# A change to a kernel

A Trainium2 kernel in raw Bass. Each change is traced through the code before it is run; then its result is given, and at the end why.

## The inputs

From the reference program:

~~~python
D_MODEL = 1024
BATCH = 1
SEQ = 512
DEPTH = 2
GRID_W = 64
CTX_LEN = 256
HEAD_DIM = 64
ATTN_DIM = D_MODEL // 2
N_Q_HEADS = ATTN_DIM // HEAD_DIM
N_KV_HEADS = N_Q_HEADS // 4
Q_PER_KV = N_Q_HEADS // N_KV_HEADS
KV_DIM = N_KV_HEADS * HEAD_DIM
GMLP_DIM = D_MODEL - ATTN_DIM
GMLP_GROUP_DIM = 128
N_GMLP_GROUPS = GMLP_DIM // GMLP_GROUP_DIM
CHUNK = 128
MIX_DIM = ATTN_DIM + GMLP_DIM
IN_DIM = ATTN_DIM + 2 * KV_DIM + 2 * GMLP_DIM
FF_DIM = 4 * D_MODEL
Q_BLOCK = 128
ROPE_THETA = 10000.0
EPS = 1e-6
N_MOD = 6
D_MIX = 1024
MLA_HEADS = 6
MLA_Q_RANK = 256
MLA_KV_RANK = 128
MLA_NOPE = 64
MLA_ROPE = 32
MLA_V = 64
POOL_WINDOWS = (2, 4, 8, 16)
POOL_GROUP = 64
POOL_WIDTH = POOL_GROUP * len(POOL_WINDOWS)
FOX_HEADS = 6
FOX_HEAD_DIM = 64
FOX_GATE_BIAS_INIT = 2.0
BLOCK_Q = 128
D_FF = 2816
IN_Q_A = MLA_Q_RANK
IN_KV_A = MLA_KV_RANK
IN_K_ROPE = MLA_ROPE
IN_POOL = POOL_WIDTH
IN_FOX_QKV = 3 * FOX_HEADS * FOX_HEAD_DIM
IN_FOX_F = FOX_HEADS
_drawn_inputs = setup_inputs
def setup_inputs(seed=0):
    out = dict(first_inputs(seed))
    for name, value in second_inputs(seed + 1).items():
        if name != "x":
            out[name + "_2"] = value
    return out
def setup_inputs(seed=0):
    import zlib
    import numpy as np
    out = dict(_drawn_inputs(seed))
    spreads = {}
    factors = {'ctx': 3.222,
     'norm1_g': 4.04,
     'q_norm_g': 8.0,
     'k_norm_g': 8.0,
     'gmlp_norm_g': 6.942,
     'b_spatial': 7.113,
     'norm2_g': 2.79,
     'ffn1_norm_2': 8.0,
     'mix_norm_2': 7.382,
     'q_a_norm_2': 8.0,
     'kv_a_norm_2': 21.626,
     'pool_scale_2': 8.0,
     'ffn2_norm_2': 8.0,
     'final_norm_2': 7.877}
    for name, (base, spread) in spreads.items():
        noise = np.random.default_rng([zlib.crc32(name.encode()), seed]).standard_normal(out[name].shape)
        drawn = base * np.exp(spread * noise) if base else spread * noise
        out[name] = __import__('jax').numpy.asarray(drawn.astype(out[name].dtype))
    for name, factor in factors.items():
        out[name] = (out[name] * factor).astype(out[name].dtype)
    return out
~~~

## The kernel

This version passes the check below. Parts that the changes do not touch are left out, as marked.

~~~python
import math
import numpy as np
import concourse.bass as bass
from concourse import mybir
F32 = mybir.dt.float32
F32R = mybir.dt.float32r
ALU = mybir.AluOpType
ACT = mybir.ActivationFunctionType
AX = mybir.AxisListType
P = 128
D = 1024
KD = D // P
T = 512
C = 256
TT = T // P
CT = C // P
EPS = 1e-6
L = 2
# ... lines 19 to 71 left out
        for half in range(2):
# ... lines 73 to 79 left out
def build_program(nc, a, out):
    from contextlib import ExitStack
    ctx = ExitStack()
    with ctx:
        slab = ctx.enter_context(nc.sbuf_tensor("slab", [P, 53120], F32))
        at = [nc.sbuf_base - 53120 * 4]
        def place(name, shape, dt=F32, offset=None):
            size = 4 * int(np.prod(shape[1:]))
            where = at[0] if offset is None else offset
            t = nc.alloc_sbuf_tensor_at(name, shape, dt, offset=where)
            if offset is None:
                at[0] += -(-size // 32) * 32
                assert at[0] <= base0 + 53120 * 4, name
            return t
# ... lines 94 to 109 left out
        scr = place("scr", [P, 12288], F32, mid0)
# ... lines 111 to 130 left out
        mv = place("mv", [P, 12, 2])
# ... lines 132 to 137 stand in the diff
        ident_r = place("ident_r", [P, P], F32R)
# ... lines 139 to 146 left out
        ident = konst[:, K_IDENT:K_IDENT + P]
        def bank(b, n=BANK):
            return ps[:, b * BANK:b * BANK + n]
        def zt(i, s="lat"):
            if s == "lat":
                return z[:, i * T:(i + 1) * T]
            return z[:, 14 * T + i * C:14 * T + (i + 1) * C]
        X = {"lat": x_lat, "ctx": x_ctx}
        HH = {"lat": hh_lat, "ctx": hh_ctx}
        HL = {"lat": hl_lat, "ctx": hl_ctx}
# ... lines 157 to 163 stand in the diff
                 "fox_vt fox_vc fox_a fox_e fox_c c_hi c_lo c_rows sel_done o_zero r_const bd_zero pool_s pool_m pool_y pool_t pool_hi pool_lo "
# ... lines 165 to 169 left out
        S = {n: ctx.enter_context(nc.semaphore(n)) for n in names + dma_names}
# ... lines 171 to 189 left out
            def at(self, name, k):
                return self.base[name] + k
        def add_norm(sets, a_col, b_col, to_h=True, block2=False):
# ... lines 193 to 200 left out
        for l in range(L):
            both = ("lat", "ctx")
            more = both if l < L - 1 else ("lat",)
# ... lines 204 to 207 left out
            def gate(i, l=l):
# ... lines 209 to 215 stand in the diff
                nq = W[s] // P
                keys = C + T if s == "lat" else C
# ... lines 218 to 220 left out
                Stage("attention", dict(s_ready=U, s_max=U, p_exp=U, p_inv=U, p_norm=U, p_turned=groups, q_his=n_prep, q_los=n_prep,
                                        pt_act=groups // 2, pt_dve=groups // 2, pv_done=U, ao_copied=8,
                                        ao_hi=4, ao_lo=4, gm_hi=4 * len(more) * (s == "lat"), gm_lo=4 * len(more) * (s == "lat")),
                      first=True, s=s, l=l, nq=nq, heads=8, qk=heads_qk, last_keys=s == more[-1],
# ... lines 225 to 235 left out
        lat = ("lat",)
        for l in range(L):
            def half(s, m):
# ... lines 239 to 271 left out
        add_norm(lat, col(R_FIN), no_shift, to_h=False, block2=True)
# ... lines 273 to 288 left out
        def feed(st, blocks, per_chunk):
            first = len(feed_pieces)
            feed_ends[id(st)] = range(len(feed_blocks), len(feed_blocks) + len(blocks))
            for l, b in blocks:
                for k0 in range(0, KD, 2):
                    feed_pieces.append((len(feed_blocks), k0))
                feed_blocks.append((l, b))
            for c, n in enumerate(per_chunk):
                feed_of[id(st), c] = range(first, first + n)
                first += n
            assert first == len(feed_pieces)
# ... lines 300 to 306 stand in the diff
                feed(st, [(0, 10), (0, 11)], [1] * 8)
            elif st.kind in ("linear_sqrelu", "linear_r") and st.l == 0 and later and st.spec.get("src", "w_ff2") == "w_ff2":
                feed(st, [later.pop(0), later.pop(0)], [1] * 8)
        assert not later and len(feed_blocks) == 20
        def feeds(st):
            return id(st) in feed_ends
# ... lines 313 to 328 left out
        def mod_slot(n):
            at0 = scr[:, 2048 + n * 4096:6144 + n * 4096] if n < 2 else z[:, 6656:10752]
            return at0.rearrange("p (k m) -> p k m", k=KD)
# ... lines 332 to 338 stand in the diff
        k_rs = {"lat": scr[:, 5888:6400], "ctx": scr[:, 6400:6656]}
# ... lines 340 to 346 stand in the diff
        def g_bank(g, s):
# ... lines 348 to 363 stand in the diff
        wkv_b = scr[:, 11392:12160].rearrange("p (a h f) -> p a h f", a=2, h=MLA_H)
        mla_kt = [scr[:, 1920 + 512 * i:2432 + 512 * i] for i in range(6)]
# ... lines 366 to 375 left out
        def att_p(st, u, n):
            if st.first:
                return scr[:, (7424, 8192, 3584)[u % 3]:(7424, 8192, 3584)[u % 3] + n]
            return (scr[:, 8064:8576], scr[:, 8576:9088], zt(0), zt(1))[u % 4][:, 0:n]
# ... lines 380 to 385 stand in the diff
        norm_rs = {"lat": scr[:, 0:512], "ctx": scr[:, 512:768]}
        norm_tmp = [scr[:, 768 + 512 * i:1280 + 512 * i] for i in range(2)]
# ... lines 388 to 413 left out
            return sum(on_act(st, j) == act for j in range(i))
# ... lines 415 to 421 stand in the diff
        def prepares(st, u):
# ... lines 423 to 447 left out
        def k_part(s):
            return k_all[:, C:C + T] if s == "lat" else k_all[:, 0:C]
# ... lines 450 to 462 left out
        with nc.Block() as block:
# ... lines 464 to 620 left out
            def _(pe):
# ... lines 622 to 671 left out
                def column_sums(n, b):
                    pe.wait_ge(S["macc"], n + 1)
                    l, blk = feed_blocks[n]
                    for m in range(4):
                        for c in range(conds_of(l, blk)):
                            mm = nc.tensor.matmul(bank(b)[:, 2 * m + c:2 * m + c + 1], feed_acc(n, c)[:, m * P:(m + 1) * P],
                                                  one_col[:], start=True, stop=True)
                    mm.then_inc(S["msum"], 1)
# ... lines 680 to 689 left out
                for st in stages:
# ... lines 691 to 742 left out
                    elif st.kind == "linear_z":
                        def free(c, s):
                            pe.wait_ge(S["z_taken"], c + (st.at("z_taken", 0) + s - 1))
# ... lines 746 to 752 left out
                        def g_turn(j):
                            for i, s, t in g_tiles(j, st.more):
                                mm = nc.tensor.transpose(g_bank(i, s)[:, t * P:(t + 1) * P], zt(10 + i, s)[:, t * P:(t + 1) * P], ident)
                            mm.then_inc(S["g_turned"], 1)
                        def g_mix(j):
                            pe.wait_ge(S["g_hat"], st.at("g_hat", j + 1))
                            for i, s, t in g_tiles(j, st.more):
                                mm = nc.tensor.matmul(g_bank(i, s)[:, t * P:(t + 1) * P], zt(10 + i, s)[:, t * P:(t + 1) * P],
                                                      ws_t[:, i, :], start=True, stop=True)
                            mm.then_inc(S["g_mixed"], 1)
# ... lines 763 to 774 stand in the diff
                            if name == "lat":
# ... lines 776 to 781 left out
                            if c == 2:
                                pe.wait_ge(S["z_taken"], st.at("z_taken", 2))
                                for s, b in (("lat", 2), ("ctx", 3)):
# ... lines 785 to 838 stand in the diff
                            pe.wait_ge(S["h_lo"], st.at("h_lo", k + 1 - KD))
# ... lines 840 to 850 left out
                        def fox_values(j):
                            pe.wait_ge(S["z_taken"], st.at("z_taken", 7 + j))
# ... lines 853 to 920 left out
                    elif st.kind == "linear_glu":
# ... lines 922 to 924 left out
                        first = st.group == 0
                        run_linear(st, free, up_banks, {"lat": st.x}, inputs="h_lo" if first else None, sums=first)
                    elif st.kind == "linear_r":
                        if st.group is None:
                            pe.wait_ge(S["ao_lo"], st.at("ao_lo", 0))
                            if "w_out" == st.src:
                                pe.wait_ge(S["gm_lo"], st.at("gm_lo", 0))
# ... lines 932 to 938 left out
# ... lines 939 to 947 stand in the diff
# ... lines 948 to 957 left out
                        def scores(u):
                            hd, qt = unit(st, u)
                            n = n_keys(st, qt)
                            if u >= s_depth(st):
# ... lines 962 to 970 stand in the diff
                                    pe.wait_ge(S["k_los"], st.qk.at("k_los", 2 + 2 * (hd // 4)))
# ... lines 972 to 1007 left out
                        def values(v):
                            hd, qt = unit(st, v)
                            done = sum(w <= v for w, _ in groups)
                            for act in (True, False):
                                n = "pt_act" if act else "pt_dve"
                                if copies(st, done, act):
# ... lines 1014 to 1020 stand in the diff
# ... lines 1021 to 1050 left out
            def _(act):
                def split(g, slot, kt, width=None):
# ... lines 1053 to 1057 left out
                    turn = turns(g, slot)
                    act.wait_ge(w_loaded[slot], turn)
# ... lines 1060 to 1063 left out
                def root(dst, src):
                    return nc.scalar.activation(dst, src, ACT.Sqrt, bias=eps_col[:, 0:1])
                def deferred_root(st):
                    use_table(ACT.Sqrt)
                    act.wait_ge(S["sum_ready"], st.at("sum_ready", 1))
                    root(rstd2, bank(4)).then_inc(S["root_ready"], 1)
# ... lines 1070 to 1077 left out
                def prepare(qk, s, hd):
# ... lines 1079 to 1085 stand in the diff
                    for x, hi, lo in split2_of(hd):
                        hi_copy(hi, x).then_inc(S["q_his"], 1)
# ... lines 1088 to 1103 left out
                for st in stages:
                    if st.kind == "setup":
# ... lines 1106 to 1114 left out
                        for i in range(2 * (TT + CT)):
                            act.wait_ge(S["x_turned"], i + 1)
                            t, k0 = i // 2, 4 * (i % 2)
                            dst = x_lat[:, k0:k0 + 4, t * P:(t + 1) * P] if t < TT else \
# ... lines 1119 to 1135 left out
                    elif st.kind == "linear_z2":
                        deferred_root(st)
                        mx = st.mixer
                        for c in range(st.chunks):
# ... lines 1140 to 1175 left out
                            if c in (10, 11, 12):
                                j = c - 10
                                act.wait_ge(S["fox_vt"], mx.at("fox_vt", j + 1))
                                nc.scalar.activation(zt(11 + j), bank(4), ACT.Copy).then_inc(S["fox_vc"], 1)
# ... lines 1180 to 1185 left out
                    elif st.kind == "linear_z":
                        up_banks = {"lat": 0, "ctx": 4}
                        def hat(j):
                            act.wait_ge(S["g_rs"], st.at("g_rs", j + 1))
                            for n, (g, s, t) in enumerate(g_tiles(j, st.more)):
                                o = nc.scalar.activation(zt(10 + g, s)[:, t * P:(t + 1) * P], g_bank(g, s)[:, t * P:(t + 1) * P],
                                                         ACT.Identity, bias=gmu[:, n, :], scale=grs[:, n, :])
                            o.then_inc(S["g_hat"], 1)
                        def g_root(j):
                            n = len(g_tiles(j, st.more))
                            act.wait_ge(S["g_var"], st.at("g_var", j + 1))
                            nc.scalar.activation(grs[:, 0:n, :], grs[:, 0:n, :], ACT.Sqrt).then_inc(S["g_root"], 1)
# ... lines 1198 to 1212 stand in the diff
                            for name in sets:
                                b = bank(up_banks[name] + c % 2, W[name])
                                if t < 4:
                                    o = nc.scalar.activation(zt(t, name), b, ACT.Identity, scale=pc[:, R_QK + st.l:R_QK + st.l + 1])
# ... lines 1217 to 1248 stand in the diff
                                split(c + (st.chunk0 + 2 + s), s, nkt)
# ... lines 1250 to 1253 left out
                    elif st.kind == "linear_sqrelu":
                        def pair(c, nkt):
                            for s in range(2):
# ... lines 1257 to 1264 left out
                                for name in st.sets:
                                    dst = m1h_lat if name == "lat" else m1h_ctx
# ... lines 1267 to 1285 left out
                    elif st.kind == "attention":
# ... lines 1287 to 1289 left out
                        for u in range(U + lag(st) + 3):
# ... lines 1291 to 1297 left out
                            if u < U:
                                n = n_keys(st, unit(st, u)[1])
                                act.wait_ge(S["s_max"], st.at("s_max", u + 1))
                                if u > lag(st):
                                    done = sum(v < u - lag(st) for v, _ in groups)
# ... lines 1303 to 1315 stand in the diff
                                    act.wait_ge(S["pool_t"], st.mixer.at("pool_t", j + 1))
# ... lines 1317 to 1329 left out
            def _(dve):
                chain = [0]
                def link(ins):
                    chain[0] += 1
                    ins.then_inc(S["dve_chain"], 1)
                    dve.wait_ge(S["dve_chain"], chain[0])
# ... lines 1336 to 1390 left out
                def prepare(n, s, hd):
                    q, hi, lo = q_rows(s, hd)
                    dve.wait_ge(S["q_his"], n)
                    low(lo, q, hi).then_inc(S["q_los"], 1)
# ... lines 1395 to 1403 left out
                def lower_k(qk, kv):
                    own = slice(64 * kv, 64 * kv + 64)
                    dve.wait_ge(S["k_his"], qk.at("k_his", 2 * kv + 2))
                    for half in range(2):
                        low(k_lo[kv][64 * half:64 * half + 64, :], k_all[own, :], k_hi[own, kv, :]
                            ).then_inc(S["k_los"], 1)
                for st in stages:
# ... lines 1411 to 1433 left out
                                link(nc.vector.tensor_tensor(sq_tmp["ctx"], x_ctx[:, m, :], x_ctx[:, m, :], ALU.mult))
                                o = nc.vector.tensor_tensor(sq_sum["ctx"], sq_sum["ctx"], sq_tmp["ctx"], ALU.add)
                            else:
                                o = nc.vector.tensor_tensor(sq_sum["ctx"], x_ctx[:, 0, :], x_ctx[:, 0, :], ALU.mult)
# ... lines 1438 to 1444 left out
                    elif st.kind == "norm":
# ... lines 1446 to 1467 left out
                        for i, (m, s) in enumerate(items):
# ... lines 1469 to 1475 left out
                            else:
                                nc.vector.scalar_tensor_tensor(X[s][:, m, :], X[s][:, m, :], st.a_col(s, m),
                                                               rstd2, ALU.mult, ALU.mult).then_inc(S["y_ready"], 1)
                        if st.to_h:
                            lower(len(items) - 1)
                    elif st.kind == "linear_z":
                        add_biases()
                        def g_stats(j, first, last):
                            tiles = g_tiles(j, st.more)
                            for n in range(first, last):
                                g, s, t = tiles[n]
                                o = nc.vector.bn_stats(stats[:, n, :], g_bank(g, s)[:, t * P:(t + 1) * P])
                            link(o)
                            for n in range(first, last):
                                o = nc.vector.bn_aggr(mv[:, n, :], stats[:, n, :])
                            link(o)
                            if last == len(tiles):
                                nc.vector.tensor_scalar(grs[:, 0:last, :], mv[:, 0:last, 1:2], EPS, None, ALU.add
                                                        ).then_inc(S["g_var"], 1)
                        def g_rstd(j):
                            n = len(g_tiles(j, st.more))
                            dve.wait_ge(S["g_root"], st.at("g_root", j + 1))
# ... lines 1498 to 1506 stand in the diff
                                    o = nc.vector.scalar_tensor_tensor(
                                        zt(10 + g, s).rearrange("p (t c) -> p t c", t=nt),
# ... lines 1509 to 1519 stand in the diff
                            link(nc.vector.tensor_tensor(rope_tmp, bank(7), rope[:, 1, :], ALU.mult))
                            link(nc.vector.tensor_tensor(zt(i), zt(i), rope[:, 0, :], ALU.mult))
                            nc.vector.tensor_tensor(dst, zt(i), rope_tmp, ALU.add).then_inc(S["q_fin"], 1)
                        def modulation_done(n, b):
                            if feeds(st):
                                due.append((feed_ends[id(st)][n], b))
                                add_biases()
                        half = len(g_tiles(0, st.more)) // 2
# ... lines 1528 to 1580 stand in the diff
                        u2 = z[:, 3 * T:5 * T].rearrange("p (j t) -> p j t", j=2)
# ... lines 1582 to 1611 left out
                                    nc.vector.tensor_tensor(zt(t), bank(c % 2), rstd2, ALU.mult).then_inc(S["z_taken"], 1)
# ... lines 1613 to 1718 left out
                    elif st.kind == "linear_glu":
                        if st.group == 0:
                            deferred_rstd(st)
                        def pair(i, nkt):
# ... lines 1723 to 1733 left out
                            nc.vector.tensor_tensor(glu_t, glu_up, glu_silu, ALU.mult).then_inc(S["t_ready"], 1)
# ... lines 1735 to 1739 left out
                    elif st.kind == "attention":
# ... lines 1741 to 1748 left out
                        for u in range(U + lag(st) + 3):
                            if u < U:
# ... lines 1751 to 1763 stand in the diff
                                dve.wait_ge(S["p_exp"], st.at("p_exp", u))
                                nc.vector.reciprocal(rinv[:, i:i + 1], rsum[:, i:i + 1]).then_inc(S["p_inv"], 1)
# ... lines 1766 to 1771 left out
                            if st.first and u >= 4 and u % 2 == 0 and u // 2 - 1 <= len(st.gm):
                                s2, g = st.gm[u // 2 - 2]
                                dve.wait_ge(S["gm_hi"], st.at("gm_hi", u // 2 - 1))
                                low(HL[s2][:, 4 + g, :], zt(6 + g, s2), HH[s2][:, 4 + g, :]).then_inc(S["gm_lo"], 1)
# ... lines 1776 to 1793 left out
            def _(pool):
                chain = [0]
                def link(ins):
                    chain[0] += 1
                    ins.then_inc(S["pool_chain"], 1)
                    pool.wait_ge(S["pool_chain"], chain[0])
# ... lines 1800 to 1885 left out
~~~

## The check

Each version is built for the chip and then run in the instruction-level simulator with its race detector on. The run must end, and the outputs must be finite and agree with the reference within bounds. A version can fail by a data race, a semaphore race, a deadlock, NaN or inf, wrong values, a read of memory that it has not written, or a refusal by the build. The simulator fills memory that was never written with NaN and refuses most reads of bytes that still belong to an earlier tile. The race detector takes semaphore waits and drains, with what follows from them, as order. Queue order serves between TensorE's matmuls and transposes, except in the row-tile case below; on another engine it does not order a compute instruction's write after an earlier compute instruction's read, whatever the distance. It also counts as data races, when nothing orders them, two engines on one PSUM bank and 32-partition quadrant, reads included; two matmuls from different row tiles of one tiling mode into one bank and quadrant; and two Pool instructions in which different Q7 cores both read or both write the same 16 partitions, the cores being counted from each operand's start partition. A wait on an engine's compute instruction covers its earlier compute instructions. Most reads of SBUF or PSUM bytes last written under another tensor's name are refused, padding included.

## Change 1, to the kernel above

~~~diff
--- before.py
+++ after.py
@@ -132,6 +132,7 @@
         grs = place("grs", [P, 12, 1])
         gmu = place("gmu", [P, 12, 1])
         rq = place("rq", [P, 6, 8])
+        nrq = place("nrq", [P, 6, 8])
         nmax = place("nmax", [P, 4])
         rsum = place("rsum", [P, 4])
         rinv = place("rinv", [P, 4])
@@ -157,7 +158,7 @@
         W = {"lat": T, "ctx": C}
         names = ("w_hi w_lo chunk_done z_taken gate_taken up_taken silu_ready relu_ready t_ready mid_hi mid_lo r_taken "
                  "sq_done sumsq sum_ready root_ready rstd_ready norm_t h_hi h_lo "
-                 "warm_zero mod_used mod_taken mod_turned mod_added fd_free macc msum madd ws_turned ws_copied g_turned g_var g_root g_rs g_hat g_mixed gm_t gm_hi gm_lo "
+                 "warm_zero mod_used mod_taken mod_turned mod_added fd_free macc msum madd ws_turned ws_copied g_turned g_var g_root g_rs g_hat g_mixed g_out gm_t gm_hi gm_lo "
                  "k_ms k_root k_rs k_n q_ms q_root q_rs q_rot q_fin k_his k_los q_his q_los v_turned v_copied "
                  "s_ready s_max p_exp p_inv p_norm p_turned pt_act pt_dve pv_done ao_copied ao_hi ao_lo "
                  "mla_sq mla_ms mla_root mla_n mla_q mla_qc mla_kr mla_qf mla_k mla_kc mla_v mla_vc "
@@ -209,7 +210,7 @@
                 return lambda s, m: modv[:, l, bass.ds(24 * i + 16 + m, 1), 0 if s == "lat" else 1]
             add_norm(both, a_col(0), b_col(0))
             Stage("linear_z", dict(z_taken=14, ws_turned=1, ws_copied=1, g_turned=2, g_var=2, g_root=2, g_rs=2, g_hat=2, g_mixed=2,
-                                   gm_t=4, ws_loaded=80, k_ms=1, k_root=1, k_rs=1, k_n=2, q_ms=2, q_root=2, q_rs=2, q_rot=5, q_fin=5,
+                                   g_out=2, gm_t=4, ws_loaded=80, k_ms=1, k_root=1, k_rs=1, k_n=2, q_ms=1, q_root=1, q_rs=1, q_rot=5, q_fin=5,
                                    k_his=4, k_los=4, q_his=1, q_los=1, v_turned=1, v_copied=1), 14, w="w_in", l=l, sets=both, more=more)
             heads_qk = stages[-1]
             for s in more[::-1]:
@@ -300,7 +301,7 @@
         later = [(1, b) for b in range(12)]
         for st in stages:
             if st.kind == "linear_z" and st.l == 0:
-                feed(st, [(0, 4), (0, 5), (0, 6), (0, 7)], [2 if c in (3, 5, 7, 9) else 1 for c in range(12)])
+                feed(st, [(0, 4), (0, 5), (0, 6), (0, 7)], [2 if c in (1, 2, 3, 4) else 1 for c in range(12)])
             elif st.kind == "linear_r" and st.src == "w_out" and st.l == 0:
                 feed(st, [(0, 8), (0, 9)], [1] * 8)
             elif st.kind == "linear_sqrelu" and st.l == 0 and st.group == 0:
@@ -332,7 +333,7 @@
         mod_rows = scr[0:2, 10240:12288]
         def mod_cols(l, b):
             return modv[:, l, 4 * b:4 * b + 4, :]
-        Z1_TILES = (4, 5, 10, 11, 12, 13, 6, 7, 8, 9, 0, 1, 2, 3)
+        Z1_TILES = (4, 5, 10, 11, 12, 13, 0, 1, 2, 3, 6, 7, 8, 9)
         ws_raw = scr[:, 7424:7936].rearrange("p (g q) -> p g q", g=4)
         ws_t = scr[:, 7936:8448].rearrange("p (g q) -> p g q", g=4)
         ws_bias = scr[:, 8448:8960].rearrange("p (g q) -> p g q", g=4)
@@ -340,7 +341,7 @@
         rope_tmp = zt(5)
         def squares(t, s):
             if t in (2, 3):
-                return zt(8 + t, s)
+                return zt(6 + t, s)
             if s == "lat":
                 return scr[:, 9472:9984] if t == 1 else scr[:, 8960:9472]
             return scr[:, 256:512] if t == 1 else scr[:, 0:256]
@@ -348,16 +349,13 @@
             return bank((2, 6)[g % 2]) if s == "lat" else ps[:, 3 * BANK + C * (g % 2):3 * BANK + C * (g % 2) + C]
         def g_tiles(j, sets):
             return [(2 * j + i, s, t) for i in range(2) for s in sets for t in range(W[s] // P)]
-        def q_sums(b, sets, i0, i1):
+        def q_sums(sets):
             nt = TT + CT * ("ctx" in sets)
-            return bank(b)[:, 0:8 * nt].rearrange("p (t h) -> p t h", h=8)[:, :, 2 * i0:2 * i1]
-        def q_scales(sets, i0, i1):
-            nt = TT + CT * ("ctx" in sets)
-            return rq[:, 0:nt, 2 * i0:2 * i1]
+            return bank(2)[:, 0:8 * nt].rearrange("p (t h) -> p t h", h=8), rq[:, 0:nt, :], nrq[:, 0:nt, :]
         def q_scale(st, u):
             hd, qt = unit(st, u)
             t = qt + (TT if st.s == "ctx" else 0)
-            return rq[:, t, hd:hd + 1]
+            return rq[:, t, hd:hd + 1], nrq[:, t, hd:hd + 1]
         k_all = scr[:, 5120:5888]
         v_all = scr[:, 6656:7424].rearrange("p (t f) -> p t f", t=6)
         wq_b = scr[:, 0:1536].rearrange("p (k h m) -> p k h m", k=2, h=MLA_H)
@@ -380,6 +378,7 @@
         def att_pt(st, u, c0, c1):
             p0 = (8960 + 768 * (u % 3)) if st.first else 9088 + 512 * (u % 3)
             return scr[:, p0 + c0:p0 + c1]
+        att_junk = scr[:, 11264:12032]
         def att_out(st, n):
             p0 = 0 if st.first else 11136
             return scr[:, p0:p0 + n]
@@ -415,7 +414,7 @@
         def lag(st):
             return 2 if st.first else 3
         def s_slot(st, u, n):
-            b = 2 * (u % 2) if st.first else u % 4
+            b = 2 - 2 * (u % 2) if st.first else u % 4
             return ps[:, b * BANK:b * BANK + n]
         def s_depth(st):
             return 2 if st.first else 4
@@ -763,12 +762,12 @@
                         def rotate(i):
                             nc.tensor.matmul(bank(7), konst[:, K_ROT64:K_ROT64 + P], zt(i), start=True, stop=True
                                              ).then_inc(S["q_rot"], 1)
-                        def q_squares(b, i0, i1):
+                        def q_squares():
                             for s in st.more:
                                 for t in range(W[s] // P):
-                                    for i in range(i0, i1):
+                                    for i in range(4):
                                         c0 = 8 * (t + TT * (s == "ctx")) + 2 * i
-                                        mm = nc.tensor.matmul(bank(b)[:, c0:c0 + 2], squares(i, s)[:, t * P:(t + 1) * P],
+                                        mm = nc.tensor.matmul(bank(2)[:, c0:c0 + 2], squares(i, s)[:, t * P:(t + 1) * P],
                                                               konst[:, K_AVG64:K_AVG64 + P:HD], start=True, stop=True)
                             mm.then_inc(S["q_ms"], 1)
                         for c, name in [(0, "lat"), (1, "lat"), (0, "ctx"), (1, "ctx")] + [(c, s) for c in range(2, 14) for s in st.more]:
@@ -785,54 +784,52 @@
                                     mm = nc.tensor.matmul(bank(b, W[s]), konst[:, K_AVG64:K_AVG64 + P], squares(4, s),
                                                           start=True, stop=True)
                                 mm.then_inc(S["k_ms"], 1)
-                                for s, b in (("lat", 6), ("ctx", 7)):
+                                for s in ("lat", "ctx"):
                                     for t in range(W[s] // P):
-                                        mm = nc.tensor.transpose(bank(b)[:, t * P:(t + 1) * P], zt(5, s)[:, t * P:(t + 1) * P], ident)
+                                        dst = bank(6)[:, t * P:(t + 1) * P] if s == "lat" else bank(3)[:, C + t * P:C + (t + 1) * P]
+                                        mm = nc.tensor.transpose(dst, zt(5, s)[:, t * P:(t + 1) * P], ident)
                                 mm.then_inc(S["v_turned"], 1)
+                            if c == 3 and feeds(st):
+                                column_sums(0, 7)
                             if c == 4:
                                 pe.wait_ge(S["k_root"], st.at("k_root", 1))
                                 pe.wait_ge(S["v_copied"], st.at("v_copied", 1))
+                                g_turn(0)
+                            if c == 5:
+                                if feeds(st):
+                                    pe.wait_ge(S["madd"], 2)
                                 pe.wait_ge(S["ws_loaded"], st.at("ws_loaded", 80))
                                 for g in range(4):
-                                    mm = nc.tensor.transpose(bank(2)[:, g * P:(g + 1) * P], ws_raw[:, g, :], ident)
+                                    mm = nc.tensor.transpose(bank(7)[:, g * P:(g + 1) * P], ws_raw[:, g, :], ident)
                                 mm.then_inc(S["ws_turned"], 1)
+                            if c == 6 and feeds(st):
+                                pe.wait_ge(S["ws_copied"], st.at("ws_copied", 1))
+                                column_sums(1, 7)
+                            if c == 7:
+                                pe.wait_ge(S["ws_copied"], st.at("ws_copied", 1))
+                                g_mix(0)
                                 if feeds(st):
-                                    column_sums(0, 7)
-                            if c == 5:
-                                pe.wait_ge(S["ws_copied"], st.at("ws_copied", 1))
-                                g_turn(0)
-                                if feeds(st):
-                                    pe.wait_ge(S["madd"], 2)
+                                    pe.wait_ge(S["madd"], 3)
                                 pe.wait_ge(S["k_n"], st.at("k_n", 2))
                                 rotate(4)
-                            if c == 6 and feeds(st):
-                                pe.wait_ge(S["q_fin"], st.at("q_fin", 1))
-                                column_sums(1, 7)
                             if c == 8:
-                                g_mix(0)
-                            if c == 9:
-                                pe.wait_ge(S["gm_t"], st.at("gm_t", 2))
+                                pe.wait_ge(S["g_out"], st.at("g_out", 1))
                                 g_turn(1)
+                            if c == 10:
+                                g_mix(1)
+                            if c in (8, 10, 11, 12):
+                                i = (8, 10, 11, 12).index(c)
+                                pe.wait_ge(S["z_taken"], st.at("z_taken", 7 + i))
+                                pe.wait_ge(S["q_fin"], st.at("q_fin", 1 + i))
+                                rotate(i)
+                            if c == 11:
+                                pe.wait_ge(S["g_out"], st.at("g_out", 2))
+                                pe.wait_ge(S["z_taken"], st.at("z_taken", 10))
+                                q_squares()
                                 if feeds(st):
-                                    pe.wait_ge(S["madd"], 3)
-                                    column_sums(2, 7)
-                            if c in (11, 12, 13):
-                                if c == 12:
-                                    g_mix(1)
-                                if c == 11 and feeds(st):
-                                    pe.wait_ge(S["madd"], 4)
-                                pe.wait_ge(S["z_taken"], st.at("z_taken", c))
-                                pe.wait_ge(S["q_fin"], st.at("q_fin", c - 10))
-                                rotate(c - 11)
-                            if c == 13:
-                                pe.wait_ge(S["gm_t"], st.at("gm_t", 4))
-                                q_squares(2, 0, 3)
-                        if feeds(st):
-                            column_sums(3, 3)
-                        pe.wait_ge(S["z_taken"], st.at("z_taken", 14))
-                        pe.wait_ge(S["q_fin"], st.at("q_fin", 4))
-                        rotate(3)
-                        q_squares(6, 3, 4)
+                                    column_sums(2, 6)
+                            if c == 12 and feeds(st):
+                                column_sums(3, 3)
                     elif st.kind == "linear_z2":
                         mx = st.mixer
                         def h_ready(k):
@@ -939,9 +936,10 @@
                         sums_of(st, (2, 6), "r_taken")
                     elif st.kind == "attention":
                         if st.first:
-                            pe.wait_ge(S["z_taken"], st.at("z_taken", 0))
-                            pe.wait_ge(S["gm_t"], st.at("gm_t", 0))
+                            pe.wait_ge(S["q_root"], st.at("q_root", 0))
                             pe.wait_ge(S["v_copied"], st.at("v_copied", 0))
+                            if st.l == 0:
+                                pe.wait_ge(S["madd"], 5)
                         else:
                             pe.wait_ge(S["r_const"], 4)
                             pe.wait_ge(S["z_taken"], st.at("z_taken", 0))
@@ -962,9 +960,7 @@
                                 pe.wait_ge(S["p_exp"], st.at("p_exp", u + 1 - s_depth(st)))
                             dst = s_slot(st, u, n)
                             if st.first and u == 1:
-                                pe.wait_ge(S["q_root"], st.at("q_root", -1))
-                                if st.l == 0:
-                                    pe.wait_ge(S["madd"], 5)
+                                pe.wait_ge(S["z_taken"], st.at("z_taken", 0))
                             if st.first:
                                 if qt == 0:
                                     pe.wait_ge(S["q_los"], st.at("q_los", hd))
@@ -1014,7 +1010,6 @@
                                     pe.wait_ge(S[n], st.at(n, copies(st, done, act)))
                             if st.first and v == 0:
                                 pe.wait_ge(S["q_fin"], st.at("q_fin", 0))
-                                pe.wait_ge(S["q_root"], st.at("q_root", 0))
                             if qt == 0 and hd >= 2:
                                 pe.wait_ge(S["ao_copied"], st.at("ao_copied", hd - 1))
                             nk = n_keys(st, qt) // P
@@ -1079,7 +1074,7 @@
                     if s == "lat":
                         act.wait_ge(S["q_fin"], qk.at("q_fin", 2 + hd // 2))
                     else:
-                        act.wait_ge(S["z_taken"], qk.at("z_taken", 11 + hd // 2))
+                        act.wait_ge(S["z_taken"], qk.at("z_taken", 7 + hd // 2))
                     q, hi, lo = q_rows(s, hd)
                     hi_copy(hi, q).then_inc(S["q_his"], 1)
                 def prepare2(st, hd):
@@ -1198,15 +1193,14 @@
                         for c in range(st.chunks):
                             split(st.chunk0 + c + 2, c % 2, KD if c < 12 else next_kt(st))
                             if c == 3:
-                                act.wait_ge(S["k_ms"], st.at("k_ms", 1))
+                                act.wait_ge(S["v_turned"], st.at("v_turned", 1))
                                 root(k_rs["lat"], bank(2))
                                 root(k_rs["ctx"], bank(3, C)).then_inc(S["k_root"], 1)
-                                act.wait_ge(S["v_turned"], st.at("v_turned", 1))
                                 nc.scalar.activation(v_all[:, 2:6, :].rearrange("p t f -> p (t f)"), bank(6), ACT.Copy)
-                                nc.scalar.activation(v_all[:, 0:2, :].rearrange("p t f -> p (t f)"), bank(7, C), ACT.Copy
+                                nc.scalar.activation(v_all[:, 0:2, :].rearrange("p t f -> p (t f)"), bank(3)[:, C:2 * C], ACT.Copy
                                                      ).then_inc(S["v_copied"], 1)
-                            if c in (7, 11):
-                                g_root((c - 7) // 4)
+                            if c in (6, 9):
+                                g_root((c - 6) // 3)
                             act.wait_ge(S["chunk_done"], st.chunk0 + c + 1)
                             t = Z1_TILES[c]
                             sets = st.sets if c < 2 else st.more
@@ -1217,32 +1211,29 @@
                                 else:
                                     o = nc.scalar.activation(zt(t, name), b, ACT.Gelu_apprx_tanh if t >= 6 else ACT.Copy)
                             if t <= 4:
-                                if t == 2:
-                                    act.wait_ge(S["gm_t"], st.at("gm_t", 1))
-                                if t == 3:
-                                    act.wait_ge(S["gm_t"], st.at("gm_t", 2))
                                 for name in sets:
                                     o = nc.scalar.activation(squares(t, name), bank(up_banks[name] + c % 2, W[name]), ACT.Square)
                             o.then_inc(S["z_taken"], 1)
-                            if c == 4:
+                            if c == 5:
                                 act.wait_ge(S["ws_turned"], st.at("ws_turned", 1))
-                                nc.scalar.activation(ws_t.rearrange("p g q -> p (g q)"), bank(2), ACT.Copy
+                                nc.scalar.activation(ws_t.rearrange("p g q -> p (g q)"), bank(7), ACT.Copy
                                                      ).then_inc(S["ws_copied"], 1)
-                            if c in (7, 11):
-                                hat((c - 7) // 4)
-                            if c in (8, 9):
-                                kv = c - 8
+                            if c in (6, 9):
+                                hat((c - 6) // 3)
+                            if c in (8, 10):
+                                kv = (c - 8) // 2
                                 act.wait_ge(S["q_fin"], st.at("q_fin", 1))
                                 for half in range(2):
                                     hi_copy(k_hi[64 * half:64 * half + 64, kv, :], k_all[64 * kv:64 * kv + 64, :]
                                             ).then_inc(S["k_his"], 1)
-                            if c == 13:
+                            if c == 11:
+                                act.wait_ge(S["q_ms"], st.at("q_ms", 1))
+                                sums, scales, _ = q_sums(st.more)
+                                root(scales, sums).then_inc(S["q_root"], 1)
+                            if c == 12:
                                 if feeds(st):
                                     act.wait_ge(S["fd_free"], 16)
                                 prepare(st, "ctx" if "ctx" in st.more else "lat", 0)
-                        for i0, i1, b in ((0, 3, 2), (3, 4, 6)):
-                            act.wait_ge(S["q_ms"], st.at("q_ms", 1 + i0 // 3))
-                            root(q_scales(st.more, i0, i1), q_sums(b, st.more, i0, i1)).then_inc(S["q_root"], 1)
                     elif st.kind == "linear_r":
                         def pair(c, nkt):
                             for s in range(2):
@@ -1303,13 +1294,14 @@
                                     act.wait_ge(S["p_turned"], st.at("p_turned", done))
                                 i = u % (lag(st) + 1)
                                 nc.scalar.activation(att_p(st, u, n), s_slot(st, u, n), ACT.Exp, bias=nmax[:, i:i + 1],
-                                                     scale=q_scale(st, u) if st.first else 1.0,
+                                                     scale=q_scale(st, u)[0] if st.first else 1.0,
                                                      accum_out=rsum[:, i:i + 1]).then_inc(S["p_exp"], 1)
                             v = u - lag(st) - 3
                             if 0 <= v < U - 1 and unit(st, v)[1] == st.nq - 1:
                                 take_out(st, unit(st, v)[0])
                             if st.first and u >= 3 and u % 2 and u // 2 <= len(st.gm):
                                 s2, g = st.gm[u // 2 - 1]
+                                act.wait_ge(S["gm_t"], st.qk.at("gm_t", g + 1))
                                 hi_copy(HH[s2][:, 4 + g, :], zt(6 + g, s2)).then_inc(S["gm_hi"], 1)
                             if not st.first and u == 6:
                                 for j in range(2):
@@ -1498,9 +1490,8 @@
                             link(nc.vector.reciprocal(grs[:, 0:n, :], grs[:, 0:n, :]))
                             nc.vector.scalar_tensor_tensor(gmu[:, 0:n, :], mv[:, 0:n, 0:1], -1.0, grs[:, 0:n, :], ALU.mult, ALU.mult
                                                            ).then_inc(S["g_rs"], 1)
-                        def gated(j):
+                        def mixed_out(j):
                             dve.wait_ge(S["g_mixed"], st.at("g_mixed", j + 1))
-                            dve.wait_ge(S["z_taken"], st.at("z_taken", 8 + 2 * j))
                             for g in (2 * j, 2 * j + 1):
                                 for s in st.more:
                                     nt = W[s] // P
@@ -1509,11 +1500,15 @@
                                         g_bank(g, s).rearrange("p (t c) -> p t c", t=nt),
                                         pc[:, R_GM + 4 * st.l + g:R_GM + 4 * st.l + g + 1],
                                         ws_bias[:, g:g + 1, :].to_broadcast([P, nt, P]), ALU.mult, ALU.add)
-                                link(o)
-                                for s in st.more:
-                                    o = nc.vector.tensor_tensor(zt(6 + g, s), zt(10 + g, s), zt(6 + g, s), ALU.mult)
-                                o.then_inc(S["gm_t"], 1)
-                        def turn(i, n, dst):
+                            o.then_inc(S["g_out"], 1)
+                        def gate_up(g, st=st):
+                            dve.wait_ge(S["g_out"], st.at("g_out", 1 + g // 2))
+                            dve.wait_ge(S["z_taken"], st.at("z_taken", 11 + g))
+                            for s in st.more:
+                                o = nc.vector.tensor_tensor(zt(6 + g, s), zt(10 + g, s), zt(6 + g, s), ALU.mult)
+                            o.then_inc(S["gm_t"], 1)
+                        st.spec["gate_up"] = gate_up
+                        def turn(i, n, dst, st=st):
                             dve.wait_ge(S["q_rot"], st.at("q_rot", n + 1))
                             if n:
                                 dve.wait_ge(S["q_fin"], st.at("q_fin", n))
@@ -1528,53 +1523,53 @@
                         for c in range(st.chunks):
                             add_pieces(st, c)
                             split(st.chunk0 + c + 2, c % 2, KD if c < 12 else next_kt(st))
+                            if c == 3:
+                                dve.wait_ge(S["k_root"], st.at("k_root", 1))
+                                nc.vector.reciprocal(k_rs["ctx"], k_rs["ctx"])
+                                modulation_done(0, 7)
                             if c == 4:
-                                dve.wait_ge(S["k_root"], st.at("k_root", 1))
-                                nc.vector.reciprocal(k_rs["lat"], k_rs["lat"])
-                                nc.vector.reciprocal(k_rs["ctx"], k_rs["ctx"]).then_inc(S["k_rs"], 1)
+                                nc.vector.reciprocal(k_rs["lat"], k_rs["lat"]).then_inc(S["k_rs"], 1)
+                            if c == 5:
+                                dve.wait_ge(S["g_turned"], st.at("g_turned", 1))
+                                g_stats(0, 0, 2 * half)
+                            if c == 6:
+                                g_rstd(0)
                                 dve.wait_ge(S["k_rs"], st.at("k_rs", 1))
                                 gk = pc[:, R_QK + 2 + st.l:R_QK + 3 + st.l]
                                 nc.vector.scalar_tensor_tensor(zt(4), zt(4), gk, k_rs["lat"], ALU.mult, ALU.mult
                                                                ).then_inc(S["k_n"], 1)
                                 nc.vector.scalar_tensor_tensor(k_part("ctx"), zt(4, "ctx"), gk, k_rs["ctx"], ALU.mult, ALU.mult
                                                                ).then_inc(S["k_n"], 1)
-                                modulation_done(0, 7)
-                            if c == 5:
-                                dve.wait_ge(S["rope_loaded"], 16)
-                                dve.wait_ge(S["g_turned"], st.at("g_turned", 1))
-                                g_stats(0, 0, half)
-                                turn(4, 0, k_part("lat"))
-                            if c == 6:
-                                g_stats(0, half, 2 * half)
                                 modulation_done(1, 7)
                             if c == 7:
-                                g_rstd(0)
+                                dve.wait_ge(S["ws_loaded"], st.at("ws_loaded", 80))
+                                mixed_out(0)
+                                dve.wait_ge(S["rope_loaded"], 16)
+                                turn(4, 0, k_part("lat"))
                             if c == 8:
-                                dve.wait_ge(S["ws_loaded"], st.at("ws_loaded", 80))
-                                gated(0)
+                                dve.wait_ge(S["g_turned"], st.at("g_turned", 2))
+                                g_stats(1, 0, 2 * half)
                             if c == 9:
-                                modulation_done(2, 7)
-                                dve.wait_ge(S["g_turned"], st.at("g_turned", 2))
-                                g_stats(1, 0, half)
-                                lower_k(st, 0)
-                            if c == 10:
-                                g_stats(1, half, 2 * half)
-                            if c == 11:
                                 g_rstd(1)
                                 turn(0, 1, zt(0))
+                            if c == 10:
+                                mixed_out(1)
+                                turn(1, 2, zt(1))
+                            if c == 11:
+                                turn(2, 3, zt(2))
+                                lower_k(st, 0)
                             if c == 12:
-                                gated(1)
-                                turn(1, 2, zt(1))
+                                turn(3, 4, zt(3))
+                                modulation_done(2, 6)
+                                dve.wait_ge(S["q_root"], st.at("q_root", 1))
+                                _, scales, negated = q_sums(st.more)
+                                link(nc.vector.reciprocal(scales, scales))
+                                nc.vector.tensor_scalar(negated, scales, -1.0, None, ALU.mult).then_inc(S["q_rs"], 1)
+                                prepare(st.at("q_his", 1), "ctx" if "ctx" in st.more else "lat", 0)
                             if c == 13:
-                                turn(2, 3, zt(2))
-                                prepare(st.at("q_his", 1), "ctx" if "ctx" in st.more else "lat", 0)
-                        for i0, i1 in ((0, 3), (3, 4)):
-                            dve.wait_ge(S["q_root"], st.at("q_root", 1 + i0 // 3))
-                            x = q_scales(st.more, i0, i1)
-                            nc.vector.reciprocal(x, x).then_inc(S["q_rs"], 1)
-                            if i0 == 0:
-                                turn(3, 4, zt(3))
-                        modulation_done(3, 3)
+                                modulation_done(3, 3)
+                                for g in range(3):
+                                    gate_up(g)
                     elif st.kind == "linear_z2":
                         deferred_rstd(st)
                         mx = st.mixer
@@ -1751,13 +1746,16 @@
                                 n = n_keys(st, unit(st, u)[1])
                                 i = u % (lag(st) + 1)
                                 dve.wait_ge(S["s_ready"], st.at("s_ready", u + 1))
-                                o = nc.vector.tensor_reduce(nmax[:, i:i + 1], s_slot(st, u, n), AX.X, ALU.max, negate=True)
                                 if st.first:
                                     if u == 0:
                                         dve.wait_ge(S["q_rs"], st.at("q_rs", 0))
-                                    link(o)
-                                    o = nc.vector.tensor_tensor(nmax[:, i:i + 1], nmax[:, i:i + 1], q_scale(st, u), ALU.mult)
-                                o.then_inc(S["s_max"], 1)
+                                    nc.vector.tensor_scalar(att_junk[:, 0:n], s_slot(st, u, n), q_scale(st, u)[1], 3e38, ALU.mult,
+                                                            ALU.min, accum_out=nmax[:, i:i + 1]).then_inc(S["s_max"], 1)
+                                else:
+                                    nc.vector.tensor_reduce(nmax[:, i:i + 1], s_slot(st, u, n), AX.X, ALU.max, negate=True
+                                                            ).then_inc(S["s_max"], 1)
+                            if st.first and st.last_keys and u == 2:
+                                st.qk.gate_up(3)
                             if 1 <= u <= U:
                                 v = u - 1
                                 i = v % (lag(st) + 1)
~~~

### Trace

1. The diff, in order.
- New tile `nrq` [P,6,8]; new semaphore `g_out` (2 per stage); `q_ms` and `q_root` drop from 2 to 1, as does `q_rs`.
- Feed pieces are doubled at chunks 1 to 4 instead of 3, 5, 7, 9.
- `Z1_TILES` puts the q tiles 0..3 at chunks 6..9 and tiles 6..9 at chunks 10..13. `squares(2/3)` move to `zt(8)`/`zt(9)`.
- `q_sums` uses one bank (2); `q_scale` returns a pair; new `att_junk` is scr 11264:12032; `s_slot` starts on bank 2.
- PE: the v transposes for ctx move to bank 3, upper half; `g_turn(0)` moves from c=5 to c=4; the `ws_raw` transposes go to bank 7 at c=5; `g_mix`, `rotate`, `q_squares` and `column_sums` are rescheduled.
- ACT: the `k_ms` wait is replaced by `v_turned`; `g_root`/`hat` run at 6 and 9; the `gm_t` waits in the square branch go; the q root runs at c=11; attention waits `gm_t`.
- DVE: `gated` becomes `mixed_out` plus `gate_up`; the unit maximum becomes a `tensor_scalar` with `accum_out`.

2. Feed counts. Cumulative pieces are 1, 3, 5, 7, 9, 10, ... 16 at c=11. Block 0 (4 pieces) is complete at c=2, block 1 at c=4, block 2 at c=7, block 3 at c=11. `column_sums` run at c=3, 6, 11, 12, each after its block. The sum is 16 and 4 blocks times 4 pieces is 16, so the assertion holds.

3. Could k and v collide in bank 3? `k_ms` writes `bank(3, C)`, and the v transposes then write columns C:2C. Both are TensorE. ACT now waits `v_turned` 1 before `root(k_rs["ctx"], bank(3, C))`; matmuls complete in program order, so that wait also covers `k_ms`. No ACT read meets a PE write there.

4. `g_turn(0)` at c=4. The lines are `pe.wait_ge(S["k_root"], ...1)`, `pe.wait_ge(S["v_copied"], ...1)`, `g_turn(0)`. The destinations are banks 2, 6 and 3. Bank 2 and bank 3 lower were last read by the roots, bank 6 and bank 3 upper by the v copies. All are ACT, all covered. The destination side closes.

5. The source side of the same call. `g_tiles(0, st.more)` gives g=0 and g=1, so PE reads `zt(10, s)` and `zt(11, s)`. `Z1_TILES[2]` is 10 and `Z1_TILES[3]` is 11: ACT writes these at chunks 2 and 3, publishing them with `z_taken` 3 and 4. Which wait gives PE `z_taken` 4?
- ACT iteration 3 runs in this order: `split`, wait `v_turned`, two roots (`k_root`), two copies (`v_copied`), `act.wait_ge(S["chunk_done"], st.chunk0 + c + 1)`, the Gelu activations into `zt(11)`, `z_taken`. Therefore `v_copied` 1 is raised before `zt(11)` is written; it covers only chunks 0 to 2.
- `free(c, s)` waits `c + (st.at("z_taken", 0) + s - 1)`. For the chunk numbered 4 that is 3: chunks 0, 1, 2, just what the two-bank rotation needs. That covers `zt(10)`, not `zt(11)`.
- The c=2 branch waits `z_taken` 2; the c=3 branch waits only `macc`, in `column_sums`.

6. Could the weight split imply it? The ACT split for chunk 4 is issued in iteration 2 (`st.chunk0 + c + 2`), and the one for chunk 5 at the head of iteration 3, both ahead of the `zt(11)` write. The matching DVE splits do not wait on ACT's `z_taken` in the printed lines. Neither gives the order.

7. How was it ordered before? `g_turn(0)` stood at c=5 behind `ws_copied` 1, which ACT raised in iteration 4 after the chunk 4 activations. That wait covered `z_taken` 4 and 5. In the new code the `ws` copy is at ACT c=5 and the PE wait for it is at c=6 and c=7, after `g_turn(0)`. The order left with the moved wait. Lines 746-752 and 776-781 are left out; the printed branches name their own `z_taken` wherever they need more than `free` gives (c=2, the rotates, `q_squares`), and this one does not.

8. The second turn: at c=8 PE waits `g_out` 1. `mixed_out(0)` follows `g_mixed` 1, which PE issued after `g_hat` 1 from ACT iteration 6, so `z_taken` 6 (tiles 12, 13) is covered. Only the first turn is exposed.

9. Do `squares(2)` and `squares(3)` in `zt(8)`, `zt(9)` survive? PE reads them in `q_squares` at c=11 after `z_taken` 10. ACT waits `q_ms` 1 in iteration 11 before chunks 12 and 13 overwrite those tiles, which orders write after read.

10. Bank 7 sequence: `column_sums(0)`, wait `madd` 2, ws transposes, wait `ws_copied`, `column_sums(1)`, wait `madd` 3, `rotate(4)`, then rotates each behind `q_fin`. Every reuse has its reader's wait. Bank 2 for `q_squares` waits `g_out` 2, and bank 6 for `column_sums(2)` has the same wait.

11. Is there a cycle? PE c=4 waits on ACT iteration 3, which needs `v_turned` from PE c=2. DVE c=12 waits `q_root` from ACT c=11, which waits `q_ms` from PE c=11, which waits `g_out` 2 from DVE c=10. All point backwards; no cycle.

12. Attention: u=0 uses banks 2 and 3 after `q_root` and `madd` 5; u=1 uses banks 0 and 1 after `z_taken`. `accum_out` with `ALU.min` over `s * -rq` gives the negated maximum if the accumulator reduces with the second op; the Trainium skill does not say. Units 0 and 1 both write `att_junk` on DVE, and the `link` that stood between them is gone; whether the check counts that write pair is not settled by its text.

13. Weighing. The exposed access is PE reading `zt(11)` at c=4 while ACT may still be writing it. PE and ACT are separate engines, and as the Trainium skill's architecture page states, they synchronise only through semaphores; none on the printed path carries the order. It occurs in layer 0's first `linear_z`, ahead of the attention question in step 12. The transposes may also pick up old contents, but the missing order is met first. The forecast is a data race on the `z` tile.

Verdict before the run: it fails with a data race (chance of passing: 14 in 100).

### Result

The version failed with a data race.

~~~text
RaceCondition: Single-core race (core 0)
READ(z_63) without proper synchronization with prior op WRITE(z_63) which is Activation instruction #55, but this READ is only synchronized with Activation instructions through #54.
Prior Instruction I-12013 : ACT Activation wait:S[chunk_done]>=4 out=[dt.float32@z_63_set+5632:[[10752, 128], [1, 512]]] in=[dt.float32@ps_set+512:[[4096, 128], [1, 512]], 0, 1, 0] func=ActivationFunctionType.Gelu_apprx_tanh 
Current Instruction I-1860 :  PE Matmult out=[dt.float32@ps_set+3072:[[4096, 128], [1, 128]]] in=[dt.float32@konst_74_set:[[1024, 128], [1, 128]], dt.float32@z_63_set+5632:[[10752, 128], [1, 128]]] start_tensor_calc=True stop_tensor_calc=True is_transpose=True tile_size=(128, 128) tile_position=(0, 0) 
~~~

## Trying a fix

Step 5 found this fault: `Matmult` I-1860 reads `z_63` at 5632, which is `zt(11)`; Activation I-12013 (#55) writes it, while PE is ordered only through #54. The repair has to supply `z_taken` 4 before `g_turn(0)`, keeping that turn at c=4.

~~~diff
--- before.py
+++ after.py
@@ -795,4 +795,5 @@
                                 pe.wait_ge(S["k_root"], st.at("k_root", 1))
                                 pe.wait_ge(S["v_copied"], st.at("v_copied", 1))
+                                pe.wait_ge(S["z_taken"], st.at("z_taken", 4))
                                 g_turn(0)
                             if c == 5:
~~~

`z_taken` 4 follows every activation of ACT chunk 3, so both source tiles are complete for the turn. ACT needs only `v_turned` from c=2 and PE chunk 3 for it, so no cycle arises, and no count changes. What remains is what the first fault may have hidden: adjacent `att_junk` writes on DVE without `link`, the accumulator's reduction by `ALU.min`, and the left-out lines. These weigh less than the closed order. Chance of passing: 72 in 100.

The patched version failed with a data race.

~~~text
RaceCondition: Single-core race (core 0)
WRITE(scr_62) without proper synchronization with prior op WRITE(scr_62) which is DVE instruction #264, but this WRITE is only synchronized with DVE instructions through #263.
Prior Instruction I-16173 : DVE TensorScalarPtr wait:S[s_ready]>=2 out=[dt.float32@scr_62_set+11264:[[12288, 128], [1, 256]], dt.float32@nmax_88_set+1:[[4, 128], [1, 1]]] in=[dt.float32@ps_set:[[4096, 128], [1, 256]], dt.float32@nrq_87_set+40:[[48, 128], [1, 1]], 300000000000000000000000000000000000000] op0=AluOpType.mult reverse0=False op1=AluOpType.min reverse1=False apply_transpose=False is_tensor_scalar_addr=False is_scalar_tensor_tensor=False is_tensor_tensor_scan=False negate_second_output=False  update:S[s_max]++1
[cut]
~~~

### A second try, on top of the first

The run shows the first fault gone and a second one, which it hid. Prior DVE #264 waits `s_ready` 2: it is the unit 1 maximum, writing `att_junk` at `scr_62` 11264. A later write there is ordered only through #263. The message is cut before naming it; unit 2's maximum is likely. Before that maximum DVE has waited `p_exp` 1, and `s_ready` 3 follows that same count, so only unit 0's maximum is covered. The change made every unit write its product to one `att_junk` and dropped `link(o)`. With the one `att_junk` kept, a repair has to put each maximum behind the one before. Waiting for `s_max` u does this with a count already raised, as `turn` does with `q_fin`; unit 0 needs none, since the previous stage ends with `p_exp` U.

~~~diff
--- before.py
+++ after.py
@@ -1751,4 +1751,6 @@
                                     if u == 0:
                                         dve.wait_ge(S["q_rs"], st.at("q_rs", 0))
+                                    else:
+                                        dve.wait_ge(S["s_max"], st.at("s_max", u))
                                     nc.vector.tensor_scalar(att_junk[:, 0:n], s_slot(st, u, n), q_scale(st, u)[1], 3e38, ALU.mult,
                                                             ALU.min, accum_out=nmax[:, i:i + 1]).then_inc(S["s_max"], 1)
~~~

Count u of `s_max` is raised by the DVE maximum of unit u-1, so the wait orders each write of `att_junk` after the previous one and cannot deadlock, since that maximum stands earlier in the same queue. No semaphore total or space changes. The remaining risk is a further fault behind this one: another user of scr 11264:12032 in left-out lines, or wrong values from the accumulated `ALU.min`. Both seem less likely than a pass. Chance of passing: 77 in 100.

The patched version passed the check.

The run confirms both waits together; neither the `s_max` hunk alone nor the version on a chip was run. The `z_taken` wait cures the read of `zt(11)`. The `s_max` wait orders writes of `att_junk`, a tile that no printed line reads, so by the printed lines it only satisfies the check. A second `att_junk` slot should also serve (not run), but not at 12032, since `scr` ends at 12288. In try 1's forecast, "ACT needs only `v_turned` from c=2 and PE chunk 3" is false: `split` also waits `w_loaded[slot]`. In try 2, "the previous stage ends with `p_exp` U" holds only where the previous stage is an attention stage; the first attention stage of a layer follows `linear_z`. That unit 0 meets no other user of those bytes there rests on left-out lines and on the run.

## Why change 1 failed

The deciding rule is from the check and the Trainium skill's architecture page: engines run in parallel and only semaphores order them. Before the change, `g_turn(0)` stood at c=5 behind `ws_copied`, which ACT raised after chunk 4's activations; that covered `zt(10)` and `zt(11)`. On a chip PE could transpose old contents of `zt(11)` into the gate's statistics, so the hazard is real there; not run.

The second fault falls under the check's rule that waits and drains are what order instructions: queue order on DVE did not serve between two writes of the same bytes. Before the change the unit maximum wrote only its own column of `nmax`, and `link(o)` stood behind it, so no bytes were shared by adjacent units. The maxima of adjacent units still go to different columns of `nmax`, and no printed line reads `att_junk`, so on a chip the order of this pair would change no result by the printed lines.

The trace in hindsight. The forecast was right. Step 5 decided it: `v_copied` is raised before `zt(11)` is written. Step 7 named the protection lost. One sentence of step 7 is false: by step 5's reading of `free` (c - 1), the rotates at c=8, 10, 11 and 12 need `z_taken` 7 to 10 where `free` gives 7, 9, 10 and 11, and `q_squares` at c=11 needs 10 where it gives 10, so of the three places named only c=2 needs more than `free` gives. The forecast does not rest on that sentence.

Step 5's figure for `free` ("that is 3") takes a value of `s` whose call is not printed; the message shows that no unseen wait covered the write. Step 7 likewise rested on left-out lines.

Step 12's first doubt is settled in the simulator: the patched version keeps the `ALU.min` accumulation and its values agree. Its second doubt was well placed: the run after the first try shows that the check does count an unordered pair of DVE writes to `att_junk` as a data race. The earlier write there was unit 1's, so for units 0 and 1 no race was reported, and the printed lines do not show what ordered them. Step 12's banks hold for the `lat` stage; the `ctx` stage, which comes first in layer 0, has 256 keys, so its units use bank 2 or bank 0 alone, as the second message shows for unit 1.

To carry over. When a read by one engine is moved earlier and its old wait stays behind, check that, for every tile read, some remaining wait's increment comes with or is ordered after that tile's write, not merely in the same loop iteration.
